# A change to a kernel

A Trainium2 kernel in raw Bass. Each change is traced through the code before it is run; then its result is given, and at the end why.

## The inputs

From the reference program:

~~~python
D_MODEL = 1024
BATCH = 1
SEQ = 256
DEPTH = 2
N_META = 16
BLOCK = 128
META_PAD = BLOCK - N_META
RMS_EPS = 1e-6
NEG_INF = -1e30
LRU_WIDTH = D_MODEL // 2
LRU_HEADS = 8
LRU_BLOCK_W = LRU_WIDTH // LRU_HEADS
CONV_W = 4
LRU_C = 8.0
ATT_HEADS = 8
ATT_KV_HEADS = 2
ATT_HEAD_DIM = 64
WINDOW = 128
ROPE_THETA = 500000.0
ROT_DIM = ATT_HEAD_DIM // 4
Q_WIDTH = ATT_HEADS * ATT_HEAD_DIM
KV_WIDTH = ATT_KV_HEADS * ATT_HEAD_DIM
AB_IN_WIDTH = 2 * LRU_WIDTH + Q_WIDTH + 2 * KV_WIDTH
AB_OUT_WIDTH = LRU_WIDTH + Q_WIDTH
SPLIT_AB = (LRU_WIDTH, 2 * LRU_WIDTH, 2 * LRU_WIDTH + Q_WIDTH, 2 * LRU_WIDTH + Q_WIDTH + KV_WIDTH)
RET_HEADS = 4
RET_QK_DIM = D_MODEL // RET_HEADS
RET_V_DIM = 2 * D_MODEL // RET_HEADS
RET_THETA = 10000.0
RET_IN_WIDTH = 6 * D_MODEL
SPLIT_RET = (D_MODEL, 2 * D_MODEL, 4 * D_MODEL)
D_FF = -(-8 * D_MODEL // (3 * 256)) * 256
F32 = jnp.float32
HEAD_DIM = 64
ROT_DIM_2 = HEAD_DIM // 4
DIFF_HEADS = 4
DIFF_VDIM = 2 * HEAD_DIM
SB_HEADS = 8
def setup_inputs(seed=0):
    out = dict(first_inputs(seed))
    for name, value in second_inputs(seed + 1).items():
        if name != "x":
            out[name + "_2"] = value
    return out
def setup_inputs(seed=0):
    import zlib
    import numpy as np
    out = dict(_drawn_inputs(seed))
    spreads = {}
    factors = {'mix_norm_ab': 2.922,
     'lru_b_a': 27.203,
     'lru_b_i': 8.0,
     'q_norm': 8.0,
     'k_norm': 8.0,
     'attn_sinks': 200.0,
     'lam_q1_2': 2.756,
     'diff_norm_g_2': 65.484,
     'g_ffn1_pre_2': 17.481,
     'g_ffn1_post_2': 109.022,
     'g_mix_post_2': 60.013,
     'g_ffn2_pre_2': 18.774,
     'g_ffn2_post_2': 139.637,
     'mix_norm_ret': 26.409,
     'ffn_norm': 5.404,
     'w_moba_o_2': 3.43,
     'g_mix_pre_2': 3.689}
    for name, (base, spread) in spreads.items():
        noise = np.random.default_rng([zlib.crc32(name.encode()), seed]).standard_normal(out[name].shape)
        drawn = base * np.exp(spread * noise) if base else spread * noise
        out[name] = __import__('jax').numpy.asarray(drawn.astype(out[name].dtype))
    for name, factor in factors.items():
        out[name] = (out[name] * factor).astype(out[name].dtype)
    return out
~~~

## The kernel

This version passes the check below. Parts that the changes do not touch are left out, as marked.

~~~python
import math
from contextlib import ExitStack
import numpy as np
import concourse.bass as bass
from concourse import mybir
F32 = mybir.dt.float32
F32R = mybir.dt.float32r
ALU = mybir.AluOpType
ACT = mybir.ActivationFunctionType
AX = mybir.AxisListType
P = 128
D = 1024
KT = D // P
META = 16
SEQ = 256
T1 = SEQ + META
T2 = SEQ
FF = 2816
NFF = FF // P
# ... lines 20 to 22 left out
SLOTS = 4
AHEAD = 2
CH = 2048
# ... lines 26 to 29 left out
TOK = [(0, META), (META, META + P), (META + P, T1)]
C_ID, C_TRI, C_ONE, C_PERM, C_NEGC, C_NEGT = (i * P for i in range(6))
# ... lines 32 to 35 left out
C_W = C_RC + 64
# ... lines 37 to 40 left out
G_MIX0, G_FFN, G_RET, G_CW, G_CB, G_BA, G_BI, G_LAM, G_QN, G_KN = 0, 8, 24, 32, 48, 52, 56, 60, 64, 65
NA = 66
G2 = NA
G_DG = G2 + 96
NB = 98
def tables():
# ... lines 47 to 49 left out
    row, col = a[:, None], a[None, :]
# ... lines 51 to 60 left out
    half = ROT // 2
# ... lines 62 to 107 left out
def build_program(nc, a):
    es = ExitStack()
    with es:
# ... lines 111 to 119 left out
        w_lo = place("w_lo", [P, SLOTS, CH], F32R, raw_at)
        w_hi, _ = new("w_hi", [P, SLOTS, CH], F32R)
        hT, _ = new("hT", [P, KT, T1])
        xn_hi, xn_at = new("xn_hi", [P, KT * T1], F32R)
        xn_lo, _ = new("xn_lo", [P, KT * T1], F32R)
        act_hi, a_at = new("act_hi", [P, NFF * T1], F32R)
        act_lo, _ = new("act_lo", [P, NFF * T1], F32R)
        _, y_at = new("Y", [P, 48 * T1])
        cst, _ = new("cst", [P, C_W])
        gcol, _ = new("gcol", [P, NA + NB])
        sacc, _ = new("sacc", [P, T1])
        std, _ = new("std", [P, T1])
        rstd, _ = new("rstd", [P, T1])
        hsq, _ = new("hsq", [P, 2, T1])
        misc, _ = new("misc", [P, 16])
        tokc, _ = new("tokc", [P, 16])
        rs1, _ = new("rs1", [P, 2, T1])
        mask_r, _ = new("mask_r", [P, 4, P], F32R)
# ... lines 138 to 150 left out
        x_nat, va, vb = layer_map(y_at, [("x_nat", [P, 3, D]), ("va", [P, P]), ("vb", [P, P])], y_end)
        out_sb, = layer_map(y_at, [("out_sb", [P, 2, D])], y_end)
        y0, e0, pt0, pts0, lru_w, c0, xsq, lamv, lamc = layer_map(y_at, [("y0", [P, 10, T1]), ("e0", [P, 8, 432]), ("pt0", [P, 4, 384]),
                                                           ("pts0", [P, T1]), ("lru_w", [P, 8, P]), ("c0", [P, M_W]), ("xsq", [P, D]), ("lamv", [P, 4, 2 * 64]), ("lamc", [P, 8])], y_end)
        xp, xc, la, li, lt, n0sq, vn0, rt0, rsw, kf, sm0, lam0, hr0, f0, hx0, dg, x3, sk8 = layer_map(
# ... lines 156 to 159 left out
        ssx, sdx, rx, r2x = (x3[:, n, :] for n in range(4))
        la2 = xp[:, :, 0:T1]
# ... lines 162 to 171 left out
        mo_hi, mo_lo = ([place(f"mo_{part}{x}", [P, 4 * T2], F32R, (qn_at, vn2_at, e2_at)[x] + q * 16 * T2) for x in range(3)]
                        for q, part in enumerate(("hi", "lo")))
        rsT = [rstd[:, 0:T1], rstd[:, 0:T2]]
# ... lines 175 to 177 left out
        ps = es.enter_context(nc.psum_tensor("banks", [P, 8 * 512], F32))
        def bank(b, n=1):
            return ps[:, b * 512:(b + n) * 512].rearrange("p (b c) -> p b c", c=512)
        ident, tri, ones = cst[:, C_ID:C_ID + P], cst[:, C_TRI:C_TRI + P], cst[:, C_ONE:C_ONE + P]
        perm, negc, negt = cst[:, C_PERM:C_PERM + P], cst[:, C_NEGC:C_NEGC + P], cst[:, C_NEGT:C_NEGT + P]
        ident_r, negc_r, negt_r, band_r = (mask_r[:, n, :] for n in range(4))
        sgn = cst[:, C_SGN:C_SGN + 384]
        eps_c, zero_c, one_c, qg8 = misc[:, 0:1], misc[:, 1:2], misc[:, 2:3], misc[:, 3:4]
        nlam = [misc[:, 4 + l:5 + l] for l in range(2)]
        sinks = misc[:, 8:16]
# ... lines 188 to 197 stand in the diff
            sem(name)
        raw_in = [S[f"raw{j}"] for j in range(4)]
        def chain(e, name):
            count = counts.setdefault(name, [0])
            def link(ins):
                count[0] += 1
                ins.then_inc(S[name], 1)
                e.wait_ge(S[name], count[0])
            return link
# ... lines 207 to 217 left out
        def load(e, n0, i, src, shape):
            if n0 >= SLOTS:
                e.wait_ge(S["pe_chunk"], n0 - SLOTS + 1 + 4 * i)
            kt, c = shape
            dst = raw[:, n0 % SLOTS, 0:kt * c].rearrange("p (k c) -> p k c", c=c)
            e.dma_start(dst, src).then_inc(raw_in[n0 % SLOTS], 16)
        def split_hi(n0, i):
            if n0 >= CHUNKS:
                return
            nc.scalar.wait_ge(raw_in[n0 % SLOTS], 16 * (n0 // SLOTS + 1) + 16 * i)
            if isinstance(i, int) and n0 in BOTH:
                nc.scalar.wait_ge(S[f"raw_up{BOTH.index(n0) % 2}"], 16 * (BOTH.index(n0) // 2 + 1))
            nc.scalar.activation(w_hi[:, n0 % SLOTS, :], raw[:, n0 % SLOTS, :], ACT.Copy).then_inc(S["w_hi"], 1)
        def split_lo(n0, i):
            if n0 >= CHUNKS:
                return
            nc.vector.wait_ge(S["w_hi"], n0 + 1 + 4 * i)
            nc.vector.tensor_tensor(w_lo[:, n0 % SLOTS, :], raw[:, n0 % SLOTS, :], w_hi[:, n0 % SLOTS, :].bitcast(F32),
                                    ALU.subtract).then_inc(S["w_lo"], 1)
# ... lines 237 to 242 left out
        def pe_narrow(e, n0, i, k0, t, first=None, halves=(0, 1)):
            e.wait_ge(S["w_lo"], n0 + 1 + 4 * i)
# ... lines 245 to 252 left out
            if 1 in halves:
                last.then_inc(S["pe_chunk"], 1)
        def pe_wide(e, n0, k, chunks, xh, xl, t, xt0=0, i=0, ready=None, free=None, order=range(8)):
            e.wait_ge(S["w_lo"], n0 + 1 + 4 * i)
            for m in order:
# ... lines 258 to 270 left out
                if k == chunks - 1 and m != 7:
                    last.then_inc(S["pe_tile"], 1)
            last.then_inc(S["pe_chunk"], 1)
        def wait_tile(e, w, m):
            name = WIDE[w]
            if m < 7:
                e.wait_ge(S["pe_tile"], 7 * w + m + 1)
            else:
                e.wait_ge(S["pe_chunk"], BASE[name] + dict(PLAN)[name])
        pe, act, dve, pool, sp = nc.tensor, nc.scalar, nc.vector, nc.gpsimd, nc.sync
# ... lines 281 to 288 left out
        def pool_sumsq(s, pi, t):
            for kt in range(KT):
                pool.wait_ge(S["hsq"], 8 * (pi - 1) + kt + 1)
                if kt == 0:
                    if s:
                        pool.wait_ge(S["stat"], s)
                    pool.tensor_copy(sacc[:, 0:t], hsq[:, 0, 0:t]).then_inc(S["hacc"], 1)
                else:
                    pool.wait_ge(S["hacc"], 8 * (pi - 1) + kt)
                    pool.tensor_tensor(sacc[:, 0:t], sacc[:, 0:t], hsq[:, kt % 2, 0:t], ALU.add).then_inc(S["hacc"], 1)
        def pe_stat(name, value, t):
            pe.wait_ge(S[name], value)
            pe.matmul(ps[:, 7 * 512:7 * 512 + t], ones, sacc[:, 0:t], start=True, stop=True).then_inc(S["stat"], 1)
        def act_std(s, t):
            act.wait_ge(S["stat"], s + 1)
            act.activation(std[:, 0:t], ps[:, 7 * 512:7 * 512 + t], ACT.Sqrt, bias=eps_c, scale=1.0 / D).then_inc(S["std"], 1)
        def dve_rstd(s, t):
            dve.wait_ge(S["std"], s + 1)
            dve.reciprocal(rstd[:, 0:t], std[:, 0:t]).then_inc(S["rstd"], 1)
            dve.wait_ge(S["rstd"], s + 1)
        def act_fill(pi, g0, base, off, t):
            for kt in range(KT):
                act.wait_ge(S["h_ready"], 8 * pi + kt + 1)
                if kt == 6:
                    act.wait_ge(S["pe_chunk"], base)
                act.activation(xn_hi[:, kt * t:(kt + 1) * t], hv(kt, off, t), ACT.Copy,
                               scale=gcol[:, g0 + kt:g0 + kt + 1]).then_inc(S["xh"], 1)
                if pi > 1 or kt >= 2:
                    act.wait_ge(S["hacc"], 8 * (pi - 1) + kt - 1)
                act.activation(hsq[:, kt % 2, 0:t], hv(kt, off, t), ACT.Square).then_inc(S["hsq"], 1)
        def dve_fill(f, kt, g0, off, t):
            dve.wait_ge(S["xh"], 8 * f + kt + 1)
            c = slice(kt * t, (kt + 1) * t)
            dve.scalar_tensor_tensor(out=xn_lo[:, c], in0=hv(kt, off, t), scalar=gcol[:, g0 + kt:g0 + kt + 1],
                                     in1=xn_hi[:, c].bitcast(F32), op0=ALU.mult, op1=ALU.subtract).then_inc(S["xl"], 1)
        def dve_residual(w, fill=None):
            for m in range(KT):
                wait_tile(dve, w, m)
                dve.tensor_tensor(hT[:, m, :], hT[:, m, :], ps[:, m * 512:m * 512 + T1], ALU.add).then_inc(S["h_ready"], 1)
# ... lines 328 to 344 left out
        def fill_wait(f, kt, tb):
            if f == 2:
                pe.wait_ge(S["xl"], 8 * 4 + kt + 1)
            else:
                pe.wait_ge(S["x2l"], 16 * (3 * ((f - 2) // 2) + 2 * (f % 2) - 1) + 8 * tb + kt + 1)
# ... lines 350 to 356 left out
        def pe_turn(j, tb, b):
            for half, done in enumerate(("yva", "yvd")):
# ... lines 359 to 363 left out
                ins.then_inc(S["yT"], 1)
        def pe_xffn(f, j):
            fi, base, dn = f - 2, BASE[f"gu{f}"], BASE[f"dn{f}"]
            def quarter(n0, u, q, tb, fill):
                b, slot = ring(f, u) + tb, n0 % SLOTS
                pe.wait_ge(S["w_lo"], n0 + 1)
# ... lines 370 to 419 left out
            a0, _, a1, _ = down_banks(f)
# ... lines 421 to 520 left out
        def act_post(j, banks, g0, ahead=None):
# ... lines 522 to 554 left out
        def dve_post(j, banks, turned, gy, g0, ahead=None):
            def leave(tb):
                a = banks[tb] * 512
                dve.wait_ge(S["ymm"] if tb == 0 else S["pe_chunk"], j + 1 if tb == 0 else POST_END[j])
                dve.wait_ge(S["yst"], 2 * j + tb + 1)
                dve.reciprocal(yrstd[:, tb:tb + 1], ystd[:, tb:tb + 1]).then_inc(S["yrs"], 1)
                dve.wait_ge(S["yrs"], 2 * j + tb + 1)
                dve.tensor_scalar(ysb[:, tb, 512:1024], ps[:, a:a + 512], yrstd[:, tb:tb + 1], None, ALU.mult).then_inc(S["yvd"], 1)
            def add(kt, tb):
                dve.wait_ge(S["yT"], 4 * j + 2 * tb + kt // 4 + 1)
                b = turned[2 * tb + kt // 4] * 512 + (kt % 4) * P
                dve.scalar_tensor_tensor(out=hcol(kt, tb), in0=ps[:, b:b + P], scalar=gcol[:, gy + kt:gy + kt + 1], in1=hcol(kt, tb),
                                         op0=ALU.mult, op1=ALU.add).then_inc(S["h2"], 1)
            def fill_lo(kt, tb):
                if g0 is None:
                    return
                dve.wait_ge(S["x2h"], 16 * j + 8 * tb + kt + 1)
                dve.scalar_tensor_tensor(out=tok(xn_lo, kt, tb), in0=hcol(kt, tb), scalar=gcol[:, g0 + kt:g0 + kt + 1],
                                         in1=tok(xn_hi, kt, tb).bitcast(F32), op0=ALU.mult, op1=ALU.subtract).then_inc(S["x2l"], 1)
# ... lines 574 to 588 left out
        def pool_fill(j, s):
            pool.wait_ge(S["x2l"], 16 * j + 16)
            pool.wait_ge(S["sq2"], 4 * j + 4)
            pool.tensor_tensor(sq4[:, :, 0:512], sq4[:, :, 0:512], sq4[:, :, 512:1024], ALU.add).then_inc(S["sa2"], 1)
            pool.wait_ge(S["sa2"], 3 * j + 1)
            pool.tensor_tensor(sq4[:, :, 0:256], sq4[:, :, 0:256], sq4[:, :, 256:512], ALU.add).then_inc(S["sa2"], 1)
            pool.wait_ge(S["sa2"], 3 * j + 2)
            pool.wait_ge(S["stat"], s)
            pool.tensor_tensor(sacc[:, 0:T2].rearrange("p (n t) -> p n t", t=P), sq4[:, :, 0:128], sq4[:, :, 128:256],
                               ALU.add).then_inc(S["sa2"], 1)
        def sp_xffn(f, w_gate, w_up, w_dn):
# ... lines 600 to 606 left out
            for q in range(2):
                n0 = base + 20 + q
                sp.wait_ge(S["pe_chunk"], n0 - SLOTS + 1)
                both = raw[:, n0 % SLOTS, :].rearrange("p (k c) -> p k c", c=512)
                sp.dma_start(both[:, :, 0:256], gv[:, 4 * q:4 * q + 4, 2560:2816]).then_inc(raw_in[n0 % SLOTS], 16)
                sp.dma_start(both[:, :, 256:512], uv[:, 4 * q:4 * q + 4, 2560:2816]).then_inc(S[f"raw_up{q}"], 16)
# ... lines 613 to 632 left out
        def dve_ffn(f, s, t):
            rs = rstd[:, 0:t]
            def gu(n0, i, k0):
# ... lines 636 to 641 left out
                if k0 % 2 == 0:
                    if c >= 2:
                        dve.wait_ge(S["al"], NPAIR * f + c - 1 + 2 * i)
                    dve.wait_ge(S["pe_chunk"], n0 + 1 + 4 * i)
                    dve.tensor_tensor(g, bank(0, 2)[:, :, 0:t], rep(rs, 2, t), ALU.mult).then_inc(S["g1"], 1)
                else:
                    dve.wait_ge(S["pe_chunk"], n0 + 1 + 4 * i)
# ... lines 649 to 671 left out
        def pool_ffn(f, t):
            rs = rep(rstd[:, 0:t], 2, t)
            def pair(c, i):
# ... lines 675 to 685 left out
                pool.tensor_tensor(lo, g, hi.bitcast(F32), ALU.subtract).then_inc(S["al"], 1)
# ... lines 687 to 707 left out
        va_rows = [(G_MIX0, a["mix_norm_ab"], 8), (G_FFN, a["ffn_norm"], 16), (G_RET, a["mix_norm_ret"], 8),
                   (G_CW, a["lru_conv_w"][0], 16), (G_CB, a["lru_conv_b"], 4), (G_BA, a["lru_b_a"].rearrange("a h w -> a (h w)"), 4),
                   (G_BI, a["lru_b_i"].rearrange("a h w -> a (h w)"), 4), (G_LAM, a["lru_lambda"], 4)]
        vb_rows = [(16 * n, a[g], 16) for n, g in enumerate(
# ... lines 712 to 717 left out
        def sp_in0(k):
            n0 = BASE["in0"] + k
            if n0 >= SLOTS:
                sp.wait_ge(S["pe_chunk"], n0 - SLOTS + 1)
            dst = raw[:, n0 % SLOTS, :].rearrange("p (k c) -> p k c", c=256)
            if k in (3, 5):
                v = a["ab_w_in"][0].rearrange("(k p) c -> p k c", p=P)
                for n in range(4):
                    m, kv = n // 2, n % 2
                    c = 1024 + 256 * kv + 64 * (k - 3) + 64 * m
                    sp.dma_start(dst[:, :, 64 * n:64 * n + 64], v[:, :, c:c + 64]).then_inc(S["raw_q" if k == 3 else "raw_r"] if n else raw_in[n0 % SLOTS], 16)
            elif k == 0:
                sp.dma_start(dst[:, 0:4, :], in0_cols(k)[:, 0:4, :]).then_inc(raw_in[n0 % SLOTS], 16)
                sp.dma_start(dst[:, 4:8, :], in0_cols(k)[:, 4:8, :]).then_inc(S["raw_h"], 16)
            else:
# ... lines 733 to 741 stand in the diff
            for row, src, rows in vb_rows:
                sp.dma_start(vb[row:row + rows, :], src.rearrange("l (k p) -> (l k) p", p=P)).then_inc(S["in_vb"], 16)
            for k in range(2, 7):
                sp_in0(k)
# ... lines 746 to 756 stand in the diff
                act.wait_ge(landed, 16)
                c = slice(1024 * half, 1024 * half + 1024)
# ... lines 759 to 777 stand in the diff
            pool.dma_start(c0[:, :], tab_m).then_inc(S["in_lru"], 16)
            pool.wait_ge(S["memz"], 2)
            for n, name in enumerate(("lru_w_a", "lru_w_i")):
                for half in range(2):
# ... lines 782 to 788 stand in the diff
            pool.wait_ge(S["in_lru"], 16 * 10)
# ... lines 790 to 806 stand in the diff
            link(dve.memset(misc[:, 0:1], EPS))
            link(dve.memset(misc[:, 2:3], 1.0))
            link(dve.memset(hr0[:, :, :], 1.0))
            link(dve.memset(sm0[:, :, :, :], 0.0))
            dve.memset(ssx, 1.0).then_inc(S["memd"], 1)
            def token_tile(kt):
                dve.wait_ge(S["xT"], kt + 1)
                dve.tensor_copy(hT[:, kt, :], ps[:, kt * 512:kt * 512 + T1]).then_inc(S["h_ready"], 1)
            def first_lo(half, name, done):
# ... lines 816 to 833 stand in the diff
            for n, (lo, hi) in enumerate(TOK):
                ins = dve.tensor_scalar(dg[0:hi - lo, n, 0:hi - lo], ident[0:hi - lo, 0:hi - lo], rx[0:hi - lo, n:n + 1], None, ALU.mult)
            ins.then_inc(S["dgr"], 1)
            dve.wait_ge(S["vecT"], 2)
            dve.tensor_copy(gcol[:, NA:NA + NB], ps[:, 7 * 512:7 * 512 + NB]).then_inc(S["gains"], 1)
            dve.wait_ge(S["gains"], 2)
            for n in (1, 5):
                c = gcol[:, G2 + 16 * n:G2 + 16 * n + 16]
                link(dve.tensor_scalar(c, c, 0.5, None, ALU.mult))
            for l in range(2):
                c = gcol[:, G_DG + l:G_DG + l + 1]
                link(dve.tensor_scalar(c, c, 1.0 - LAM_INIT[l], None, ALU.mult))
        Q0T, KRT, VT = 4, 8, 9
        TCOLS = ((0, 16, META), (16, 160, P), (160, 432, P))
        GROUP_BANKS = ((4, 5, 6, 7), (0, 1, 2, 3))
        def sp_in(name, w, peel, loops, tail):
            v = w.rearrange("(k p) c -> p k c", p=P)
            def narrow(n0, i, k0):
                src = v[:, :, k0 * 256:k0 * 256 + 256] if isinstance(i, int) else v[:, :, bass.ds(k0 * 256 + i * 1024, 256)]
                load(sp, n0, i, src, (KT, 256))
            sweep(sp, BASE[name], 0, peel, loops, tail, narrow)
        def sp_out0():
# ... lines 856 to 859 left out
            for k in range(2, 4):
                n0 = base + k
                sp.wait_ge(S["pe_chunk"], n0 - SLOTS + 1)
                for kv, landed in enumerate((raw_in[n0 % SLOTS], S[f"raw_up{k - 2}"])):
                    r = 512 + 256 * kv + 128 * (k - 2)
                    dst = raw[64 * kv:64 * kv + 64, n0 % SLOTS, :].rearrange("p (j c) -> p j c", c=D)
                    sp.dma_start(dst, w[r:r + 128, :].rearrange("(j d) c -> d j c", d=64)).then_inc(landed, 16)
# ... lines 867 to 873 left out
        def pe_l0():
            base = BASE["in0"]
            def half(k, m):
                n0, slot = base + k, (base + k) % SLOTS
                pe.wait_ge(S["w_lo"], n0 + 1)
                out = ps[:, (2 * (k % 2) + m) * 512:(2 * (k % 2) + m) * 512 + T1]
                for kt in range(KT):
                    w = slice(kt * 256 + m * P, kt * 256 + (m + 1) * P)
                    wh, wl = w_hi[:, slot, w], w_lo[:, slot, w]
                    xh, xl = xn_hi[:, kt * T1:(kt + 1) * T1], xn_lo[:, kt * T1:(kt + 1) * T1]
                    pe.matmul(out, wh, xh, start=(kt == 0), stop=False)
                    pe.matmul(out, wh, xl, start=False, stop=False)
                    last = pe.matmul(out, wl, xh, start=False, stop=(kt == KT - 1))
                if m:
                    last.then_inc(S["pe_chunk"], 1)
# ... lines 889 to 893 left out
            def squares(j0, j1, at, first):
# ... lines 895 to 901 left out
                ins.then_inc(S["sqm0"], 1)
            def gates(kt):
                pe.wait_ge(S["xcd"], kt + 1)
                if kt >= 2:
                    pe.wait_ge(S["lru_r"], kt - 1)
                b = (4 + 2 * (kt % 2)) * 512
                mm(ps[:, b:b + T1], lru_w[:, kt, :], xc[:, kt, :], True, True)
                mm(ps[:, b + 512:b + 512 + T1], lru_w[:, 4 + kt, :], xc[:, kt, :], True, True).then_inc(S["gate_mm"], 1)
            def scores(g):
# ... lines 911 to 928 left out
                ins.then_inc(S["sc0"], 1)
            def turn_p(g):
# ... lines 931 to 936 left out
                for s in range(4):
                    e, r = e0[:, 4 * g + s, :], slice(32 * s, 32 * s + 32)
                    mm(ps[r, bs[0] + 384:bs[0] + 512], e[:, 16:48], ident, True)
                    mm(ps[r, bs[1] + 384:bs[1] + 512], e[:, 160:192], ident, True)
                    ins = mm(ps[r, bs[2] + 384:bs[2] + 400], e[0:META, 0:32], ident[0:META, 0:META], True, True)
                ins.then_inc(S["tr0"], 1)
            def attend(g):
                pe.wait_ge(S["ptd"], g + 1)
                pe.wait_ge(S["pta"], g + 1)
                pe.wait_ge(S["vn0"], 1)
                for pair in range(2):
                    b = GROUP_BANKS[g][pair] * 512
                    for step in range(3):
                        for kv in range(2):
                            s = 2 * pair + kv
                            out, vc = ps[64 * kv:64 * kv + 64, b:b + T1], slice(64 * kv, 64 * kv + 64)
                            r = slice(32 * s, 32 * s + META)
                            if step == 0:
                                mm(out, vn0[r, 0, vc], pts0[r, :], True)
                            elif step == 1:
                                mm(out[:, META:T1], vn0[:, 1, vc], pt0[:, s, 0:256])
                            else:
                                ins = mm(out[:, META + P:T1], vn0[:, 2, vc], pt0[:, s, 256:384], False, True)
                ins.then_inc(S["pv0"], 1)
# ... lines 961 to 974 stand in the diff
            for n in (1, 2, 0):
                lo, hi = TOK[n]
                ins = mm(ps[:, 7 * 512 + lo:7 * 512 + hi], ones[0:hi - lo, :], dg[0:hi - lo, n, 0:hi - lo], n == 1, n == 0)
            ins.then_inc(S["rbc"], 1)
            half(1, 1)
            pe.wait_ge(S["ed"], 1)
            half(2, 0)
            half(2, 1)
            pe.wait_ge(S["in_lru"], 16 * 10)
            gates(0)
            pe.wait_ge(S["rcp0"], 1)
            gates(1)
            pe.wait_ge(S["ed"], 2)
            half(3, 0)
            gates(2)
            gates(3)
            half(3, 1)
            pe.wait_ge(S["lru_r"], 4)
            pe.wait_ge(S["ea"], 1)
            pe.wait_ge(S["ed"], 3)
            swap((KRT,), 4).then_inc(S["perm0"], 1)
            squares(4, 5, 6 * 512, True)
            for s in range(4):
# ... lines 998 to 1004 stand in the diff
            pe.wait_ge(S["kd0"], 1)
            swap((Q0T, Q0T + 1), 4).then_inc(S["perm0"], 1)
            pe.wait_ge(S["hrs"], 1)
            squares(0, 2, 6 * 512, True)
            half(4, 1)
            pe.wait_ge(S["kd0"], 2)
# ... lines 1011 to 1020 stand in the diff
            half(5, 1)
            pe.wait_ge(S["ed"], 4)
            half(6, 0)
            pe.wait_ge(S["ed"], 6)
            swap((Q0T + 2, Q0T + 3), 2).then_inc(S["perm0"], 1)
            pe.wait_ge(S["ea"], 3)
# ... lines 1027 to 1033 stand in the diff
            out0 = BASE["out0"]
            def out(k, ms):
                n0, slot = out0 + k, (out0 + k) % SLOTS
                pe.wait_ge(S["w_lo"], n0 + 1)
                if k < 2:
                    pe.wait_ge(S["yrnn"], 1)
                else:
                    pe.wait_ge(S["xcat_l"], k - 1)
                for m in ms:
# ... lines 1043 to 1045 left out
                    for j in range(2):
                        c, w = (2 * k + j) * T1, slice(j * D + m * P, j * D + (m + 1) * P)
                        xh, xl = xn_hi[:, c:c + T1], xn_lo[:, c:c + T1]
                        pe.matmul(o, w_hi[:, slot, w], xh, start=(k == 0 and j == 0), stop=False)
                        pe.matmul(o, w_hi[:, slot, w], xl, start=False, stop=False)
                        last = pe.matmul(o, w_lo[:, slot, w], xh, start=False, stop=(k == 3 and j == 1))
                    if k == 3 and m < 7:
                        last.then_inc(S["pe_tile"], 1)
# ... lines 1054 to 1060 left out
            out(0, (2, 3, 0, 1)).then_inc(S["pe_chunk"], 1)
            out(1, (2, 3, 0, 1)).then_inc(S["pe_chunk"], 1)
            for m in range(4):
                last = out(2, (m,))
                if m == 3:
                    last.then_inc(S["pe_chunk"], 1)
                out(3, (m,))
            out(3, (4, 5, 6, 7)).then_inc(S["pe_chunk"], 1)
        def dve_l0():
            link = chain(dve, "chain_dve")
            base, out0 = BASE["in0"], BASE["out0"]
            rs2, rs1t = rep(rsT[0], 2, T1), rstd[:, 0:T1]
            def conv(kt):
                w = lambda j: gcol[:, G_CW + 4 * j + kt:G_CW + 4 * j + kt + 1]
                x = xc[:, kt, :]
                link(dve.tensor_scalar(x, xp[:, kt, 0:T1], w(0), gcol[:, G_CB + kt:G_CB + kt + 1], ALU.mult, ALU.add))
                for j in range(1, 4):
                    ins = dve.scalar_tensor_tensor(out=x, in0=xp[:, kt, j:j + T1], scalar=w(j), in1=x, op0=ALU.mult, op1=ALU.add)
                    if j < 3:
                        link(ins)
                    else:
                        ins.then_inc(S["xcd"], 1)
            def chunk_out(k, dst):
                dve.wait_ge(S["pe_chunk"], base + k + 1)
                dve.tensor_tensor(dst, bank(2 * (k % 2), 2)[:, :, 0:T1], rs2, ALU.mult).then_inc(S["ed"], 1)
            def factors(q, c0_, c1_):
                dve.wait_ge(S["hrs"], q)
                x = f0[:, :, c0_:c1_]
                link(dve.reciprocal(x, hr0[:, :, c0_:c1_]))
                return link(dve.tensor_tensor(x, x, rx.unsqueeze(2).to_broadcast([P, 3, c1_ - c0_]), ALU.mult))
# ... lines 1091 to 1103 stand in the diff
                for n, (lo, hi, m) in enumerate(TCOLS):
                    ins = dve.tensor_reduce(slots4(sm0[0:m, 0, n, :], g), v[0:m, :, :, lo:hi], AX.X, ALU.max)
                link(ins)
                h = slice(4 * g, 4 * g + 4)
                sk = sk8[:, h].unsqueeze(1).to_broadcast([P, 3, 4])
                link(dve.tensor_tensor(sm0[:, 0, :, h], sm0[:, 0, :, h], f0[:, :, h], ALU.mult))
                link(dve.tensor_tensor(sm0[:, 0, :, h], sm0[:, 0, :, h], sk, ALU.max))
                link(dve.tensor_scalar(sm0[:, 1, :, h], sm0[:, 0, :, h], -1.0, None, ALU.mult))
                dve.tensor_tensor(sm0[:, 3, :, h], sm0[:, 1, :, h], sk, ALU.add).then_inc(S["mx0"], 1)
            def normalise(g):
                dve.wait_ge(S["ex0"], g + 1)
                h = slice(4 * g, 4 * g + 4)
                link(dve.tensor_tensor(sm0[:, 2, :, h], sm0[:, 2, :, h], sm0[:, 3, :, h], ALU.add))
                link(dve.reciprocal(sm0[:, 4, :, h], sm0[:, 2, :, h]))
                for n, (lo, hi, m) in enumerate(TCOLS):
                    e = e0[0:m, h, lo:hi]
                    dve.tensor_tensor(e, e, sm0[0:m, 4, n, h].unsqueeze(2).to_broadcast([m, 4, hi - lo]), ALU.mult).then_inc(S["pr0"], 1)
            def turned(g):
                dve.wait_ge(S["pta"], g + 1)
                dve.tensor_copy(pt0[:, :, :], bank(GROUP_BANKS[g][0], 4)[:, :, 0:384]).then_inc(S["ptd"], 1)
            def heads_lo(g):
                dve.wait_ge(S["xcat_h"], 1 + g)
                at0, b = (4 + 2 * g) * T1, GROUP_BANKS[g][0]
                dve.tensor_tensor(tiles(xn_lo[:, at0:at0 + 2 * T1], T1), bank(b, 2)[:, :, 0:T1],
                                  tiles(xn_hi[:, at0:at0 + 2 * T1], T1).bitcast(F32), ALU.subtract).then_inc(S["xcat_l"], 1)
            split_lo(base + 2, 0)
            dve.wait_ge(S["memz"], 1)
            dve.wait_ge(S["rcp0"], 1)
            chunk_out(0, xp[:, 0:2, 3:3 + T1])
            dve.wait_ge(S["ed"], 1)
            conv(0)
            conv(1)
            dve.wait_ge(S["lru_i"], 1)
            link(dve.tensor_scalar(lam0[:, 2, :], lam0[:, 1, :], 2.0, None, ALU.add))
            dve.reciprocal(lam0[:, 2, :], lam0[:, 2, :]).then_inc(S["lru_s"], 1)
            chunk_out(1, xp[:, 2:4, 3:3 + T1])
            split_lo(base + 3, 0)
            dve.wait_ge(S["ed"], 2)
            conv(2)
            conv(3)
            dve.wait_ge(S["pe_chunk"], base + 3)
            dve.tensor_tensor(y0[:, VT, :], ps[:, 512:512 + T1], rs1t, ALU.mult).then_inc(S["ed"], 1)
            split_lo(base + 4, 0)
            dve.wait_ge(S["in_lru"], 16 * 10)
            link(dve.tensor_copy(sk8.rearrange("p (t k) -> p t k", k=2), sinks.rearrange("p (k t) -> p t k", t=4)))
            for l in range(2):
                for n in range(2):
                    q, k = lamv[:, 2 * n, 64 * l:64 * l + 64], lamv[:, 2 * n + 1, 64 * l:64 * l + 64]
                    dve.tensor_tensor_reduce(q, q, k, 1.0, 0.0, ALU.mult, ALU.add,
                                             lamc[:, 2 * l + n:2 * l + n + 1]).then_inc(S["lamd"], 1)
            dve.wait_ge(S["perm0"], 1)
            link(dve.tensor_tensor(rsw[:, 0, :], ps[:, 2048:2048 + T1], cst[:, C_SIN:C_SIN + T1], ALU.mult))
            dve.wait_ge(S["rc0"], 1)
            dve.tensor_tensor(kf[:, :], rt0[:, 4, :], rsw[:, 0, :], ALU.add).then_inc(S["kd0"], 1)
            factors(1, 8, 10)
# ... lines 1159 to 1178 stand in the diff
            split_lo(out0, 0)
            for kt in range(4):
                ins = dve.tensor_tensor_scan(xc[:, kt, :], la[:, kt, :], lt[:, kt, :], 0.0, ALU.mult, ALU.add)
            link(ins)
            normalise(0)
            chunk_out(6, y0[:, 2:4, :])
            rope_q(1)
            factors(3, 4, 8)
            dve.wait_ge(S["gelu"], 1)
            dve.tensor_tensor(lt[:, :, :], xc[:, :, :], y0[:, 0:4, :], ALU.mult).then_inc(S["scan"], 1)
            turned(0)
            dve.wait_ge(S["yrnh"], 1)
            dve.tensor_tensor(tiles(xn_lo[:, 0:4 * T1], T1), lt[:, :, :], tiles(xn_hi[:, 0:4 * T1], T1).bitcast(F32),
                              ALU.subtract).then_inc(S["yrnn"], 1)
# ... lines 1193 to 1207 left out
        def act_l0():
# ... lines 1209 to 1211 left out
            def heads_std(q, j0, j1, at):
                act.wait_ge(S["sqm0"], q)
# ... lines 1214 to 1218 left out
                ins.then_inc(S["hrs"], 1)
# ... lines 1220 to 1229 left out
            def turned_meta(g):
# ... lines 1231 to 1234 left out
                act.activation(pts0[:, 0:META], ps[:, c:c + META], ACT.Copy).then_inc(S["pta"], 1)
            def heads_hi(g):
                act.wait_ge(S["pv0"], g + 1)
                at0, b = (4 + 2 * g) * T1, GROUP_BANKS[g][0]
                act.activation(tiles(xn_hi[:, at0:at0 + 2 * T1], T1), bank(b, 2)[:, :, 0:T1], ACT.Copy).then_inc(S["xcat_h"], 1)
            split_hi(base + 2, 0)
            act.wait_ge(S["rbc"], 1)
            act.activation(rstd[:, 0:T1], ps[:, 7 * 512:7 * 512 + T1], ACT.Copy).then_inc(S["rcp0"], 1)
            link(act.activation(ee, gcol[:, G_LAM:G_LAM + 4], ACT.Abs))
            act.activation(ee, ee, ACT.Exp, scale=-1.0).then_inc(S["lru_i"], 1)
            act.wait_ge(S["raw_q"], 48)
            split_hi(base + 3, 0)
            split_hi(base + 4, 0)
            act.wait_ge(S["pe_chunk"], base + 3)
            act.activation(y0[:, KRT, :], ps[:, 0:T1], ACT.Copy, scale=gcol[:, G_KN:G_KN + 1])
            act.activation(n0sq[:, 4, :], ps[:, 0:T1], ACT.Square).then_inc(S["ea"], 1)
            for kt in range(4):
                act.wait_ge(S["gate_mm"], kt + 1)
                b = (4 + 2 * (kt % 2)) * 512
                act.activation(la[:, kt, :], ps[:, b:b + T1], ACT.Sigmoid, bias=gcol[:, G_BA + kt:G_BA + kt + 1])
                act.activation(li[:, kt, :], ps[:, b + 512:b + 512 + T1], ACT.Sigmoid,
                               bias=gcol[:, G_BI + kt:G_BI + kt + 1]).then_inc(S["lru_r"], 1)
            act.wait_ge(S["lru_a"], 1)
            act.wait_ge(S["lru_r"], 4)
            for kt in range(4):
                act.activation(lt[:, kt, :], la[:, kt, :], ACT.Tanh, scale=lam0[:, 0, kt:kt + 1])
            act.wait_ge(S["pe_chunk"], base + 4)
# ... lines 1262 to 1268 stand in the diff
            heads_std(2, 0, 2, 6 * 512)
            split_hi(base + 6, 0)
            act.wait_ge(S["lamd"], 4)
            act.activation(lamc[:, 4:8], lamc[:, 0:4], ACT.Exp).then_inc(S["lamd"], 1)
# ... lines 1273 to 1281 stand in the diff
            split_hi(out0 + 1, 0)
            act.wait_ge(S["ed"], 7)
            act.activation(y0[:, 0:4, :], y0[:, 0:4, :], ACT.Gelu_apprx_tanh).then_inc(S["gelu"], 1)
            turned_meta(0)
            act.wait_ge(S["scan"], 1)
            act.activation(tiles(xn_hi[:, 0:4 * T1], T1), lt[:, :, :], ACT.Copy).then_inc(S["yrnh"], 1)
            split_hi(out0 + 2, 0)
            heads_hi(0)
# ... lines 1290 to 1296 left out
        def pool_l0():
            link = chain(pool, "chain_pool")
            lam, ee, s_, s2, p_ = (lam0[:, n, :] for n in range(5))
            pool.wait_ge(S["lru_s"], 1)
            link(pool.tensor_tensor(s_, ee, s_, ALU.mult))
            link(pool.tensor_tensor(s2, s_, s_, ALU.mult))
            link(pool.tensor_scalar(p_, s2, 1.0 / 17, 1.0 / 15, ALU.mult, ALU.add))
# ... lines 1304 to 1310 left out
            pool.tensor_scalar(lam, lam, -8.0, None, ALU.mult).then_inc(S["lru_a"], 1)
            pool.wait_ge(S["in_cst"], 16)
            for n, (src, t0, t1, i0) in enumerate((("ea", KRT, KRT + 1, 4), ("ea", Q0T, Q0T + 2, 0), ("ed", Q0T + 2, Q0T + 4, 2))):
                if n == 2:
                    pool.wait_ge(S["ed"], 5)
                    pool.tensor_tensor(n0sq[:, 2:4, :], rsw[:, :, :], rsw[:, :, :], ALU.mult).then_inc(S["ea"], 1)
                pool.wait_ge(S[src], (1, 2, 6)[n])
                pool.tensor_tensor(rt0[:, i0:i0 + t1 - t0, :], y0[:, t0:t1, :], rep(cst[:, C_COS:C_COS + T1], t1 - t0, T1),
                                   ALU.mult).then_inc(S["rc0"], 1)
                if n == 1:
                    pool.wait_ge(S["lru_r"], 4)
                    pool.wait_ge(S["xcd"], 4)
                    pool.tensor_tensor(li[:, :, :], li[:, :, :], xc[:, :, :], ALU.mult).then_inc(S["lru_b"], 1)
# ... lines 1324 to 1388 left out
        def dve_l1():
            link = chain(dve, "chain_dve")
            base = BASE["in1"]
            def leave_chunk(n0, i, k0):
                dve.wait_ge(S["pe_chunk"], n0 + 1 + 4 * i)
# ... lines 1394 to 1407 left out
            def decay(h):
# ... lines 1409 to 1412 left out
                dve.tensor_tensor(pz1[0:META, h % 2, :], ps[0:META, 2560:2560 + T1],
                                  rtab[0:META, R_D0 + T1 * h:R_D0 + T1 * (h + 1)], ALU.mult).then_inc(S["rpt"], 1)
# ... lines 1415 to 1441 left out
        def rope1(e, v, ta, tb, link, done):
            x1, x2 = (v.rearrange("p (h two) t -> p two h t", two=2)[:, n] for n in range(2))
            cos, sin = rep(rtab[:, R_COS:R_COS + T1], 4, T1), rep(rtab[:, R_SIN:R_SIN + T1], 4, T1)
            def first():
                e.wait_ge(S["in_ret"], 16)
                e.wait_ge(S["evac"], EVB["in1"] + 8)
                link(e.tensor_tensor(ta, x1, cos, ALU.mult))
            return [first,
# ... lines 1450 to 1453 left out
                    lambda: e.tensor_tensor(x2, x2, tb, ALU.add).then_inc(S[done], 1)]
# ... lines 1455 to 2013 left out
        def _(e):
# ... lines 2015 to 2030 left out
        def _(e):
# ... lines 2032 to 2048 left out
        def _(e):
# ... lines 2050 to 2066 left out
        def _(e):
# ... lines 2068 to 2086 left out
        def _(e):
# ... lines 2088 to 2115 left out
~~~

## The check

Each version is built for the chip and then run in the instruction-level simulator with its race detector on. The run must end, and the outputs must be finite and agree with the reference within bounds. A version can fail by a data race, a semaphore race, a deadlock, NaN or inf, wrong values, a read of memory that it has not written, or a refusal by the build. The simulator fills memory that was never written with NaN and refuses most reads of bytes that still belong to an earlier tile.

## Change 1, to the kernel above

~~~diff
--- before.py
+++ after.py
@@ -188,10 +188,10 @@
         S = {}
         def sem(name):
             S[name] = es.enter_context(nc.semaphore(name))
-        for name in """in_x in_va in_vb memd xsd dgr rbc rcp0 ed ea hrs kd0 ropeq0 ptd pta yrnh raw_q raw_r raw_h w_h0 w_l0 lru_s in_cst in_lru in_ret out_dram raw0 raw1 raw2 raw3 w_hi w_lo pe_chunk pe_tile h_ready stat std rstd
+        for name in """in_x in_x2 in_va in_vb memd xsd dgr rbc rcp0 ed ea hrs kd0 ptd pta yrnh raw_q raw_r raw_h w_h0 w_l0 lru_s in_cst in_lru in_ret out_dram raw0 raw1 raw2 raw3 w_hi w_lo pe_chunk pe_tile h_ready stat std rstd
             xh xl g1 silu silur act ah al evac hsq hacc
-            raw_up0 raw_up1 gmm gsil gact gT fh fl ymm ysq yst yrs yva yvd yT h2 x2h x2l sq2 sa2 vecT gains xT memz masks hb0 xcd gate_mm
-            lru_r lru_i lru_a lru_t lru_m lru_b scan gelu yrnn sqm0 perm0 rc0 vt0 vn0 sc0
+            raw_up0 raw_up1 gmm gsil gact gT fh fl ymm ysq yst yrs yva yvd yT h2 x2h x2l sq2 sa2 vecT gains xT memz masks xcd gate_mm
+            lru_r lru_i lru_a lru_m lru_b scan gelu yrnn sqm0 perm0 rc0 vn0 sc0
             mx0 ex0 pr0 tr0 pv0 xcat_h xcat_l retsil ropeq ropek vtr vnc rsc rpt rpv rcp rsq rsm rstdr ron rog rog_hi
             fcopy_act sc2 mxh mxl sig qs8 mgm qev qrp qtr qcp vev gev wmm mg mga mpc mtr mx2 ex2 pr2 tr2 ptc2 pv2 ov2 sb1 sb2 sbe sbw dsq dsm
             dstd dnorm m_hi m_lo chain_dve chain_pool chain_act lamd fint fcopy""".split():
@@ -733,9 +733,12 @@
                 sp.dma_start(dst, in0_cols(k)).then_inc(raw_in[n0 % SLOTS], 16)
         def sp_start():
             sp.dma_start(cst[:, 0:P], tab_c[:, 0:P]).then_inc(S["in_x"], 16)
-            sp.dma_start(x_nat[0:META, 0, :], a["meta_tokens"]).then_inc(S["in_x"], 16)
             sp.dma_start(x_nat[:, 1, :], a["x"][0][0:P, :]).then_inc(S["in_x"], 16)
-            sp.dma_start(x_nat[:, 2, :], a["x"][0][P:2 * P, :]).then_inc(S["in_x"], 16)
+            sp.dma_start(x_nat[:, 2, :], a["x"][0][P:2 * P, :]).then_inc(S["in_x2"], 16)
+            sp.dma_start(x_nat[0:META, 0, :], a["meta_tokens"]).then_inc(S["in_x2"], 16)
+            for row, name in ((G_QN, "q_norm"), (G_KN, "k_norm")):
+                for half in range(2):
+                    sp.dma_start(va[row:row + 1, half * 64:half * 64 + 64], a[name]).then_inc(S["in_va"], 16)
             sp_in0(0)
             sp_in0(1)
             sp.dma_start(cst[:, P:C_W], tab_c[:, P:C_W]).then_inc(S["in_cst"], 16)
@@ -746,11 +749,8 @@
         def act_start():
             for row, src, rows in va_rows:
                 act.dma_start(va[row:row + rows, :], src.rearrange("l (k p) -> (l k) p", p=P)).then_inc(S["in_va"], 16)
-            for row, name in ((G_QN, "q_norm"), (G_KN, "k_norm")):
-                for half in range(2):
-                    act.dma_start(va[row:row + 1, half * 64:half * 64 + 64], a[name]).then_inc(S["in_va"], 16)
             def fill_hi(kt):
-                act.wait_ge(S["h_ready"], kt + 1)
+                act.wait_ge(S["xT"], kt + 1)
                 act.activation(xn_hi[:, kt * T1:(kt + 1) * T1], ps[:, kt * 512:kt * 512 + T1], ACT.Copy,
                                scale=gcol[:, G_MIX0 + kt:G_MIX0 + kt + 1]).then_inc(S["xh"], 1)
             def first_hi(half, landed, done):
@@ -759,19 +759,24 @@
                 act.activation(w_hi[:, 0, c], raw[:, 0, c], ACT.Copy).then_inc(S[done], 1)
             link = chain(act, "chain_act")
             act.wait_ge(S["memd"], 2)
-            act.wait_ge(S["in_x"], 64)
-            for n, (lo, hi) in enumerate(TOK):
-                link(act.activation(xsq[0:hi - lo, :], x_nat[0:hi - lo, n, :], ACT.Square, accum_out=ssx[0:hi - lo, n:n + 1]))
-            first_hi(0, raw_in[0], "w_h0")
+            act.activation(sdx, ssx, ACT.Sqrt)
             act.wait_ge(S["gains"], 1)
             for kt in range(KT):
                 fill_hi(kt)
+                if kt == 2:
+                    first_hi(0, raw_in[0], "w_h0")
             first_hi(1, S["raw_h"], "w_hi")
             split_hi(1, 0)
+            act.wait_ge(S["in_x"], 32)
+            act.wait_ge(S["in_x2"], 32)
+            for n, (lo, hi) in enumerate(TOK):
+                link(act.activation(xsq[0:hi - lo, :], x_nat[0:hi - lo, n, :], ACT.Square, accum_out=ssx[0:hi - lo, n:n + 1]))
             act.activation(sdx, ssx, ACT.Sqrt, bias=eps_c, scale=1.0 / D).then_inc(S["xsd"], 1)
         def pool_start():
             pool.memset(xp[:, :, 0:3], 0.0).then_inc(S["memz"], 1)
             pool.memset(lru_w[:, :, :], 0.0).then_inc(S["memz"], 1)
+            pool.wait_ge(S["in_x"], 32)
+            pool.wait_ge(S["in_x2"], 32)
             for n, name in enumerate(("lam_q1_2", "lam_k1_2", "lam_q2_2", "lam_k2_2")):
                 pool.dma_start(lamv[:, n, :], a[name].rearrange("l d -> (l d)").partition_broadcast(P)).then_inc(S["in_lru"], 16)
             pool.dma_start(sinks, a["attn_sinks"].rearrange("l d -> (l d)").partition_broadcast(P)).then_inc(S["in_lru"], 16)
@@ -782,7 +787,6 @@
                     src = a[name][0].rearrange("(k two) i j -> two i k j", two=2)[half]
                     pool.dma_start(lru_w[half * 64:half * 64 + 64, 4 * n:4 * n + 4, half * 64:half * 64 + 64],
                                   src).then_inc(S["in_lru"], 16)
-            pool.wait_ge(S["in_x"], 64)
             pool.wait_ge(S["in_cst"], 16)
             for n, c in enumerate((C_ID, C_NEGC, C_NEGT)):
                 pool.tensor_copy(mask_r[:, n, :], cst[:, c:c + P]).then_inc(S["masks"], 1)
@@ -790,17 +794,21 @@
             pool.tensor_copy(band_r, c0[:, M_BAND:M_BAND + P]).then_inc(S["masks"], 1)
         def pe_start():
             pe.wait_ge(S["memd"], 1)
-            for _ in range(8):
+            for _ in range(4):
                 pe.matmul(ps[:, 7 * 512:7 * 512 + 256], hsq[:, 0, 0:P], hsq[:, 0, 0:256], start=True, stop=True)
-            pe.wait_ge(S["in_x"], 64)
+            def turn_tile(kt, n):
+                lo, hi = TOK[n]
+                b = kt * 512
+                return pe.transpose(ps[:, b + lo:b + hi], x_nat[0:hi - lo, n, kt * P:(kt + 1) * P], ident[0:hi - lo, 0:hi - lo])
+            pe.wait_ge(S["in_x"], 32)
             for kt in range(KT):
-                b = kt * 512
-                for n, (lo, hi) in enumerate(TOK):
-                    m = hi - lo
-                    ins = pe.transpose(ps[:, b + lo:b + hi], x_nat[0:m, n, kt * P:(kt + 1) * P], ident[0:m, 0:m])
-                ins.then_inc(S["xT"], 1)
+                turn_tile(kt, 1)
             pe.wait_ge(S["in_va"], 16 * (len(va_rows) + 4))
             pe.transpose(ps[:, 7 * 512 + 288:7 * 512 + 288 + NA], va[0:NA, :], ident[0:NA, 0:NA]).then_inc(S["vecT"], 1)
+            pe.wait_ge(S["in_x2"], 32)
+            for kt in range(KT):
+                turn_tile(kt, 2)
+                turn_tile(kt, 0).then_inc(S["xT"], 1)
         def dve_start():
             link = chain(dve, "chain_dve")
             dve.memset(hsq[:, :, :], 0.0).then_inc(S["memd"], 1)
@@ -816,18 +824,29 @@
                 dve.wait_ge(S[name], 1)
                 c = slice(1024 * half, 1024 * half + 1024)
                 dve.tensor_tensor(w_lo[:, 0, c], raw[:, 0, c], w_hi[:, 0, c].bitcast(F32), ALU.subtract).then_inc(S[done], 1)
-            for kt in range(KT - 1):
-                token_tile(kt)
+            def first_fill(kt):
+                dve.wait_ge(S["xh"], kt + 1)
+                c = slice(kt * T1, (kt + 1) * T1)
+                dve.scalar_tensor_tensor(out=xn_lo[:, c], in0=ps[:, kt * 512:kt * 512 + T1], scalar=gcol[:, G_MIX0 + kt:G_MIX0 + kt + 1],
+                                         in1=xn_hi[:, c].bitcast(F32), op0=ALU.mult, op1=ALU.subtract).then_inc(S["xl"], 1)
             dve.wait_ge(S["vecT"], 1)
             dve.tensor_copy(gcol[:, 0:NA], ps[:, 7 * 512 + 288:7 * 512 + 288 + NA]).then_inc(S["gains"], 1)
-            token_tile(KT - 1)
             dve.wait_ge(S["gains"], 1)
             link(dve.tensor_scalar(qg8, gcol[:, G_QN:G_QN + 1], 0.125, None, ALU.mult))
+            for kt in range(2):
+                first_fill(kt)
+                token_tile(kt)
             first_lo(0, "w_h0", "w_l0")
-            for kt in range(KT):
-                dve_fill(0, kt, G_MIX0, 0, T1)
+            for kt in range(2, 5):
+                first_fill(kt)
             first_lo(1, "w_hi", "w_lo")
+            for kt in range(5, KT):
+                first_fill(kt)
+            for kt in (2, 3):
+                token_tile(kt)
             split_lo(1, 0)
+            for kt in range(4, KT):
+                token_tile(kt)
             dve.wait_ge(S["xsd"], 1)
             link(dve.reciprocal(rx, sdx))
             link(dve.scalar_tensor_tensor(out=r2x, in0=rx, scalar=1.0 / 64, in1=rx, op0=ALU.mult, op1=ALU.mult))
@@ -961,14 +980,18 @@
             for kt in range(KT):
                 if kt in (0, 4):
                     pe.wait_ge(S["w_lo" if kt else "w_l0"], 1)
-                pe.wait_ge(S["xl"], max(kt + 1, 2))
+                pe.wait_ge(S["xl"], kt + 1)
+                if kt == 0:
+                    pe.wait_ge(S["h_ready"], 2)
                 for m in range(2):
                     last = product(pe, m, 0, kt * 256 + m * P, xn_hi[:, kt * T1:(kt + 1) * T1], xn_lo[:, kt * T1:(kt + 1) * T1],
                                    T1, kt == 0, kt == KT - 1)
             last.then_inc(S["pe_chunk"], 1)
+            pe.wait_ge(S["h_ready"], 4)
+            half(1, 0)
+            pe.wait_ge(S["h_ready"], KT)
             pe.wait_ge(S["in_vb"], 16 * len(vb_rows))
             pe.transpose(ps[:, 7 * 512:7 * 512 + NB], vb[0:NB, :], ident[0:NB, 0:NB]).then_inc(S["vecT"], 1)
-            half(1, 0)
             pe.wait_ge(S["dgr"], 1)
             pe.wait_ge(S["gains"], 2)
             pe.wait_ge(S["in_cst"], 16)
@@ -998,7 +1021,7 @@
                 mm(ps[32 * s:32 * s + 32, 5 * 512:5 * 512 + P], y0[:, VT, 0:32], ident, True)
             for n in (1, 2):
                 ins = pe.transpose(ps[:, 5 * 512 + n * P:5 * 512 + (n + 1) * P], y0[:, VT, TOK[n][0]:TOK[n][1]], ident)
-            ins.then_inc(S["vt0"], 1)
+            ins.then_inc(S["perm0"], 1)
             half(4, 0)
             pe.wait_ge(S["ea"], 2)
             pe.wait_ge(S["vn0"], 1)
@@ -1011,10 +1034,9 @@
             for n in (1, 2, 0):
                 lo, hi = TOK[n]
                 ins = mm(ps[:, 7 * 512 + lo:7 * 512 + hi], hx0[0:hi - lo, n, :], ident[0:hi - lo, 0:hi - lo], n == 1, n == 0)
-            ins.then_inc(S["hb0"], 1)
+            ins.then_inc(S["rbc"], 1)
             half(5, 0)
-            pe.wait_ge(S["ropeq0"], 1)
-            pe.wait_ge(S["kd0"], 3)
+            pe.wait_ge(S["kd0"], 4)
             pe.wait_ge(S["hrs"], 2)
             pe.wait_ge(S["masks"], 4)
             scores(0)
@@ -1027,7 +1049,7 @@
             squares(2, 4, 3 * 512 + 288, False)
             half(6, 1)
             turn_p(0)
-            pe.wait_ge(S["ropeq0"], 2)
+            pe.wait_ge(S["kd0"], 5)
             pe.wait_ge(S["ed"], 7)
             scores(1)
             attend(0)
@@ -1091,13 +1113,13 @@
             def rope_q(g):
                 b = (4, 2)[g] * 512
                 q = y0[:, Q0T + 2 * g:Q0T + 2 * g + 2, :]
-                dve.wait_ge(S["perm0"], 2 + g)
+                dve.wait_ge(S["perm0"], 3 + g)
                 if g:
                     dve.wait_ge(S["hrs"], 3)
                 link(dve.tensor_tensor(rsw[:, :, :], ps[:, b:b + 1024].rearrange("p (n c) -> p n c", c=512)[:, :, 0:T1],
                                        rep(cst[:, C_SIN:C_SIN + T1], 2, T1), ALU.mult))
                 dve.wait_ge(S["rc0"], 2 + g)
-                dve.tensor_tensor(q, rt0[:, 2 * g:2 * g + 2, :], rsw[:, :, :], ALU.add).then_inc(S["ropeq0"], 1)
+                dve.tensor_tensor(q, rt0[:, 2 * g:2 * g + 2, :], rsw[:, :, :], ALU.add).then_inc(S["kd0"], 1)
             def maxima(g):
                 dve.wait_ge(S["sc0"], g + 1)
                 v = group_view(g)
@@ -1159,20 +1181,20 @@
             dve.tensor_copy(hx0.rearrange("p n (k d) -> p n k d", d=64), f0[:, :, 8:10].unsqueeze(3).to_broadcast([P, 3, 2, 64])).then_inc(S["kd0"], 1)
             rope_q(0)
             split_lo(base + 5, 0)
-            dve.wait_ge(S["hb0"], 1)
+            dve.wait_ge(S["rbc"], 2)
             dve.wait_ge(S["kd0"], 1)
             dve.tensor_tensor(kf[:, :], kf[:, :], ps[:, 7 * 512:7 * 512 + T1], ALU.mult).then_inc(S["kd0"], 1)
             chunk_out(4, y0[:, 0:2, :])
             factors(2, 0, 4)
             split_lo(base + 6, 0)
-            dve.wait_ge(S["lru_t"], 1)
+            dve.wait_ge(S["lru_m"], 1)
             dve.scalar_tensor_tensor(out=lt[:, :, :], in0=la2, scalar=1.0, in1=lt[:, :, :], op0=ALU.add, op1=ALU.mult).then_inc(S["lru_m"], 1)
             maxima(0)
             dve.wait_ge(S["pe_chunk"], base + 6)
             dve.tensor_copy(rsw[:, :, :], bank(2, 2)[:, :, 0:T1]).then_inc(S["ed"], 1)
             dve.wait_ge(S["ed"], 5)
             dve.tensor_scalar(y0[:, Q0T + 2:Q0T + 4, :], rsw[:, :, :], qg8, None, ALU.mult).then_inc(S["ed"], 1)
-            dve.wait_ge(S["lru_m"], 2)
+            dve.wait_ge(S["lru_m"], 3)
             link(dve.memset(lt[:, :, 0:1], 1.0))
             dve.wait_ge(S["lru_b"], 1)
             link(dve.tensor_tensor(lt[:, :, :], lt[:, :, :], li[:, :, :], ALU.mult))
@@ -1262,7 +1284,7 @@
             act.activation(y0[:, Q0T:Q0T + 2, :], bank(2, 2)[:, :, 0:T1], ACT.Copy, scale=qg8)
             act.activation(n0sq[:, 0:2, :], bank(2, 2)[:, :, 0:T1], ACT.Square).then_inc(S["ea"], 1)
             heads_std(1, 4, 5, 6 * 512)
-            act.wait_ge(S["vt0"], 1)
+            act.wait_ge(S["perm0"], 2)
             act.activation(vn0[:, :, :], ps[:, 5 * 512:5 * 512 + 3 * P].rearrange("p (n c) -> p n c", c=P), ACT.Copy).then_inc(S["vn0"], 1)
             act.wait_ge(S["raw_r"], 48)
             split_hi(base + 5, 0)
@@ -1273,9 +1295,9 @@
             for kt in range(4):
                 ins = act.activation(la[:, kt, :], la[:, kt, :], ACT.Exp, scale=lam0[:, 0, kt:kt + 1])
             link(ins)
-            act.activation(la2, la[:, :, :], ACT.Square).then_inc(S["lru_t"], 1)
+            act.activation(la2, la[:, :, :], ACT.Square).then_inc(S["lru_m"], 1)
             split_hi(out0, 0)
-            act.wait_ge(S["lru_m"], 1)
+            act.wait_ge(S["lru_m"], 2)
             act.activation(lt[:, :, :], lt[:, :, :], ACT.Sqrt, scale=-1.0).then_inc(S["lru_m"], 1)
             exponentials(0)
             heads_std(3, 2, 4, 3 * 512 + 288)
~~~

### Trace

1. Hunks in order.
 - Semaphore list: adds `in_x2`; drops `ropeq0`, `hb0`, `lru_t`, `vt0`.
 - `sp_start`: x_nat loads split over `in_x` and `in_x2`; the four `q_norm`/`k_norm` loads of `va` rows 64, 65 move here.
 - `act_start`: those loads leave; `fill_hi` waits on `xT`; a dummy Sqrt on `sdx` appears; first weight split after kt 2; the Square passes move to the end.
 - `pool_start`: waits on `in_x`, `in_x2` move ahead of the DMAs.
 - `pe_start`: 4 warm-ups; transposes split into tile 1, then `va`, then tiles 2 and 0.
 - `dve_start`: `first_fill` reads PSUM; gains copy first; token copies spread out.
 - `pe_l0`: waits on `h_ready` 2, 4, 8; `half(1, 0)` moves before the vb transpose; semaphores renamed to `perm0`, `rbc`, `kd0`.
 - `rope_q`, `dve_l0`, `act_l0`: matching counts on `perm0`, `kd0`, `rbc`, `lru_m`.

2. Input counts. `in_x` gets ident and x tile 1, so 32. `in_x2` gets x tile 2 and meta, so 32. Every wait asks for 32, the full total. `va_rows` has 8 entries and four more come from SP, so `16 * (len(va_rows) + 4)` = 192 is again the full total. Rows 64 and 65 are disjoint from the ACT rows 0 to 63. `turn_tile(kt, 1)` needs ident and `x_nat[:, 1]`, both under `in_x`. Closed.

3. Dummy Sqrt. `act.activation(sdx, ssx, ACT.Sqrt)` follows `memd` 2, and the memset of `ssx` is the second increment, so the input is written. Later the same ACT queue writes `ssx` through `accum_out` and then `sdx`. The Trainium skill gives ACT a strict FIFO, and linked Squares with waits lie in between. DVE reads `sdx` only after `xsd`. Closed.

4. Late Squares and x_nat. Can y0 overwrite x_nat first? x_nat covers floats 0 to 3071 of the Y region; y0 row 9 begins at 2448. DVE writes y0 only in `dve_l0`, after its wait on `xsd`, which ACT raises after the Squares. ACT's own y0 writes come later on its queue, behind the waits of the linked Squares. `lru_w` and `xsq` lie beyond y0 and e0 (2720 + 3456 = 6176), clear of x_nat. Closed.

5. Start-up progress. ACT: `gains` 1, `xT` 1 to 3, fills 0 to 2, `w_h0`, fills 3 to 7, `w_hi` 1, then `w_hi` 2. DVE: fills 0, 1 and tokens 0, 1 (`h_ready` 2), then `w_h0`, fills 2 to 4, `w_hi` 1, fills 5 to 7, tokens 2, 3, `split_lo(1, 0)` on `w_hi` 2, tokens 4 to 7, then `xsd`. PE asks for `w_l0`, `xl` 1 and `h_ready` 2 at kt 0, `w_lo` 1 at kt 4, `xl` 8 at kt 7, then `h_ready` 4 and `w_lo` 2 in `half(1, 0)`, then `h_ready` 8. ACT waits on no DVE result after `gains`. No cycle shows.

6. Banks of the token tiles. ACT reads bank kt after `xT` kt+1. DVE's `first_fill(kt)` reads it after `xh` kt+1, so the two readers never meet. `token_tile(kt)` follows on DVE. If `product` writes banks m = 0, 1 (its body is left out), `h_ready` 2 covers them. Banks 2 and 3 are written by `half(1, m)` after `h_ready` 4; the vb transpose writes bank 7 after `h_ready` 8. `first_fill` has one PSUM tensor input, legal on VectorE. Closed.

7. Bank 7 at start. Before the change all 24 token transposes preceded the `va` transpose, so once `vecT` 1 rose PE left bank 7 alone until the vb transpose. Now:
 `pe.transpose(ps[:, 7 * 512 + 288:...], va[0:NA, :], ...).then_inc(S["vecT"], 1)`
 `pe.wait_ge(S["in_x2"], 32)`
 `turn_tile(kt, 2)` and `turn_tile(kt, 0)` for kt 0 to 7.
At kt 0 the writes go to bank 0, at kt 3 to bank 3, at kt 7 to ps columns 3584+144 to 3584+271 and 3584+0 to 3584+15: bank 7, all quadrants. DVE meanwhile does `dve.wait_ge(S["vecT"], 1)` and `dve.tensor_copy(gcol[:, 0:NA], ps[:, 7 * 512 + 288:7 * 512 + 288 + NA])`. Does anything hold PE at kt 7 until that read ends? PE's only wait in between is `in_x2`, raised by SP DMAs that do not depend on DVE. `gains` 1 is not waited on by PE there. The columns are disjoint (0 to 271 against 288 to 353), but the Trainium skill states that a TensorE write and a VectorE read in one bank and quadrant collide even at disjoint columns, and says to guard by bank × quadrant. So the pair is unordered.

8. Can timing save it? Fourteen transposes stand between `vecT` and the first bank-7 write, while the copy is 66 columns, so on a usual schedule the copy likely ends first. That is distance, not an edge. The surrounding code orders even read against read: `rope_q(1)` waits on `hrs` 3 before reading banks 2 and 3, where ACT reads columns at 3*512+288, and the old `fill_hi` waited on `h_ready` although `xT` gave the data. Only the bank-7 gains read lacks such an edge.

9. Merged `perm0`: KRT swap 1, value transposes 2, Q0 swap 3, Q2 swap 4, all PE in program order. DVE waits 1, then 3+g = 3 and 4; ACT waits 2 for `vn0`. Closed.

10. Merged `kd0`, all DVE: kf add 1, hx0 copy 2, `rope_q(0)` 3, kf mult 4, `rope_q(1)` 5. PE waits 1, 2, 4, 5. `scores(0)` needs both q (3) and kf (4); `scores(1)` needs 5. Closed.

11. `rbc`: first broadcast 1, hx0 broadcast 2, both PE. ACT waits 1, DVE waits 2. `lru_m`: ACT Square 1, DVE 2 after waiting 1, ACT Sqrt 3 after waiting 2, DVE waits 3. Increments alternate by waits, so no count is ambiguous. Lines left out might still use a dropped name; nothing printed does.

12. Weighing. Counts, progress, aliasing and values hold. The one fault is the unordered pair in PSUM bank 7: DVE's read of the gain columns against PE's later transposes of kt 7. It is certain as a missing order, though only possible as an overlap in time. The forecast is a bank conflict reported as a data race; a check that looks only at actual overlap would probably let the version pass.

Verdict before the run: it fails with a data race (chance of passing: 36 in 100).

### Result

The version failed with a data race.

~~~text
PsumBankConflict: PSUM bank conflict (core 0): DVE READ(banks) and the earlier PE WRITE(banks) both use PSUM bank 7, partitions 0-31, and nothing orders them: the earlier instruction is PE instruction #28 and engine DVE is only synchronized with PE instructions through #13.
Prior Instruction I-962 :  PE Matmult out=[dt.float32@banks_set+3728:[[4096, 128], [1, 128]]] in=[dt.float32@cst_58_set:[[1760, 128], [1, 128]], dt.float32@x_nat_73_set+2944:[[3072, 128], [1, 128]]] start_tensor_calc=True stop_tensor_calc=True is_transpose=True tile_size=(128, 128) tile_position=(0, 0) 
Current Instruction I-13390 : DVE TensorCopy wait:S[vecT]>=1 out=[dt.float32@gcol_59_set:[[164, 128], [1, 66]]] in=[dt.float32@banks_set+3872:[[4096, 128], [1, 66]]]  update:S[gains]++1
~~~

## Trying a fix

Step 7 found this fault. PE's `turn_tile(7, 1)` precedes `vecT` 1, so PE #28, writing at `banks_set+3728` (bank 7, column 144), is `turn_tile(7, 2)`; DVE, synchronized only through #13, reads column 288. PE must wait for `gains` 1 before that tile.

~~~diff
--- before.py
+++ after.py
@@ -808,4 +808,6 @@
             pe.wait_ge(S["in_x2"], 32)
             for kt in range(KT):
+                if kt == KT - 1:
+                    pe.wait_ge(S["gains"], 1)
                 turn_tile(kt, 2)
                 turn_tile(kt, 0).then_inc(S["xT"], 1)
~~~

With the wait, both later bank 7 transposes follow the completed gain copy. No cycle arises: DVE raises `gains` 1 after only `vecT` 1, which PE has already raised. The second `gains` increment follows `vecT` 2, hence this wait, so its count is unambiguous. Banks 0 to 6 have no other reader before `xT`. The remaining risk is a second fault hidden by this one, in left-out lines such as the body of `product`; the renamed counts trace cleanly, so a pass is likely. Chance of passing: 87 in 100.

The patched version failed with a data race.

~~~text
RaceCondition: Single-core race (core 0)
WRITE(x3_102) without proper synchronization with prior op READ(x3_102) which is Activation instruction #9, but this WRITE is only synchronized with Activation instructions through #0.
Prior Instruction I-11656 : ACT Activation wait:S[memd]>=2 out=[dt.float32@x3_102_set+3:[[12, 128], [1, 3]]] in=[dt.float32@x3_102_set:[[12, 128], [1, 3]], 0, 1, 0] func=ActivationFunctionType.Sqrt 
Current Instruction I-11682 : ACT Activation wait:S[in_x2]>=32 out=[dt.float32@xsq_83_set:[[1024, 16], [1, 1024]], dt.float32@x3_102_set:[[12, 16], [1, 1]]] in=[dt.float32@x_nat_73_set:[[3072, 16], [1, 1024]], 0, 1, 0] func=ActivationFunctionType.Square  update:S[chain_act]++1
~~~

### A second try, on top of the first

The first fault is gone: no bank 7 conflict is reported, and another fault that it hid now shows. Step 3 closed it wrongly. The dummy Sqrt, I-11656, reads `ssx`, columns 0 to 2 of `x3`, and signals nothing. I-11682, the first linked Square over `x_nat[0:META, 0]`, later writes `ssx` column 0 through `accum_out`. ACT is synchronized with its own instructions only through #0, short of read #9; issue order alone does not cover this write after a read, and the Squares' links start only at that write. The change added the unlinked `act.activation(sdx, ssx, ACT.Sqrt)`. A completion wait between them would repair this pair. Linking the dummy supplies it and also orders both writes of `sdx`, while keeping the early Sqrt.

~~~diff
--- before.py
+++ after.py
@@ -760,5 +760,5 @@
             link = chain(act, "chain_act")
             act.wait_ge(S["memd"], 2)
-            act.activation(sdx, ssx, ACT.Sqrt)
+            link(act.activation(sdx, ssx, ACT.Sqrt))
             act.wait_ge(S["gains"], 1)
             for kt in range(KT):
~~~

The link increments `chain_act` and waits for it, so the dummy has read `ssx` and written `sdx` before any later ACT write of either. The printed `chain` keeps its count by name through `counts.setdefault`, so later links likely shift together; a literal wait on `chain_act` in left-out lines is the risk. The wait cannot block, since the dummy needs only `memd` 2. A third fault further into the layer is possible, though the other printed reorderings trace cleanly. Chance of passing: 83 in 100.

The patched version passed the check.

The runs confirm both waits: after the first try the bank 7 conflict was gone and the race on `ssx` showed; with the link the check passes. The patched version was not run on a chip. It cures both faults and keeps the change. The second wait meets the rule of the check. On a chip the overwrite of `ssx` was hardly at risk even without it, since ACT is a strict FIFO and eleven activations stand between the dummy and the first Square (inferred, not run). The first try placed the remaining risk in left-out lines, but the second fault stood in printed ones. The fear about `chain_act` guessed at left-out lines.

## Why change 1 failed

The rule that decides the first fault, in the message and the Trainium skill on PSUM, is that two engines sharing bank and quadrant need an order, even at disjoint columns. In the kernel before the change every token transpose preceded `vecT`, which protected the gains read.

The second fault has its own rule: the check wants an instruction that overwrites bytes to be ordered after the completion of an earlier read of them, on the same engine too. A wait placed after the overwriting instruction does not order it. Before the change no ACT instruction read `ssx` ahead of the Squares, and `memd` 2 ordered them after its memset.

On a chip the skill gives an error and wrong data if the accesses overlap. Fourteen transposes stand between them, so overlap is possible but probably rare (not run).

The trace in hindsight. Step 7 decided the first fault, and the fourteen transposes of step 8 agree with #13 and #28. Step 8's guess that the copy likely ends first is not borne out in the simulator: the message names the kt 7 write as the earlier instruction.

Step 3 is wrong for this check. The FIFO did not count as an order, and no link lay between the dummy's read of `ssx` and the first Square's write of it; the links lie only before the final Sqrt. Step 12's "The one fault" falls with it. Its remark about a check that sees only real overlap was a guess; missing order alone fails here.

Step 6 rested on the left-out body of `product`; the patched version's pass is consistent with its reading.

To carry over. When a signalled PSUM operation is moved ahead of other TensorE writes, list each later write to the same bank and find the wait that holds it until the reader has finished, even if the columns are disjoint. When an instruction is added, ask the same of every byte it reads and a later instruction overwrites, on its own engine too.
